# A change to a kernel

A Trainium2 kernel in raw Bass. Each change is traced through the code before it is run; then its result is given, and at the end why.

## The inputs

From the reference program:

~~~python
D_MODEL = 1024
BATCH = 1
SEQ = 256
DEPTH = 1
D_CONV = D_MODEL
CONV_WIDTH = 3
N_HEADS = 16
HEAD_DIM = 64
D_ATTN = N_HEADS * HEAD_DIM
ATTN_PATTERNS = ((128, 1), (512, 4), (2048, 16))
QB = 128
IN_COLS = 4 * D_CONV + 4 * D_ATTN + 2 * D_MODEL
EPS = 1e-6
DEPTH_2 = 2
N_MEM = 256
MAIN_W = 3 * D_MODEL // 4
N_HEADS_2 = MAIN_W // HEAD_DIM
MEM_HEADS = 4
MEM_W = D_MODEL - MAIN_W
MEM_HEAD_DIM = MEM_W // MEM_HEADS
MIX_W = MAIN_W + MEM_W
NSA_KV_HEADS = 1
NSA_KV_W = NSA_KV_HEADS * HEAD_DIM
CMP_LEN = 32
CMP_STRIDE = 16
CMP_HIDDEN = 4 * HEAD_DIM
SLC_BLOCK = 64
SLC_TOPK = 16
WINDOW = 512
NSA_Q_CHUNK = 64
FORCE_SCORE = 1.0e4
MOBA_BLOCK = 256
MOBA_TOPK = 3
MOBA_Q_CHUNK = 8
REL_BUCKETS = 32
REL_MAX_DIST = 128
D_FF = 2816
CONV_W = 3
N_A = DEPTH_2 // 2
N_B = DEPTH_2 - N_A
ALPHA = (2.0 * DEPTH_2) ** 0.25
BETA = (8.0 * DEPTH_2) ** -0.25
LN_EPS = 1e-5
NEG_INF = -1e30
TINY = 1e-30
A_IN = sum(A_IN_SIZES)
B_IN_SIZES = (MAIN_W, MEM_W)
B_IN = sum(B_IN_SIZES)
def setup_inputs(seed=0):
    out = dict(first_inputs(seed))
    for name, value in second_inputs(seed + 1).items():
        if name != "x":
            out[name + "_2"] = value
    return out
def setup_inputs(seed=0):
    import zlib
    import numpy as np
    out = dict(_drawn_inputs(seed))
    spreads = {}
    factors = {'norm_g': 3.77,
     'b_merge': 8.0,
     'final_g': 2.834,
     'a_cmp_pe_k_2': 8.0,
     'a_cmp_w1_k_2': 3.04,
     'a_cmp_w2_k_2': 3.168,
     'a_cmp_pe_v_2': 5.93,
     'a_w_mem_kv_2': 2.859,
     'b_w_mem_kv_2': 2.878,
     'ffn_conv_b_2': 8.0}
    for name, (base, spread) in spreads.items():
        noise = np.random.default_rng([zlib.crc32(name.encode()), seed]).standard_normal(out[name].shape)
        drawn = base * np.exp(spread * noise) if base else spread * noise
        out[name] = jnp.asarray(drawn.astype(out[name].dtype))
    for name, factor in factors.items():
        out[name] = (out[name] * factor).astype(out[name].dtype)
    return out
~~~

## The kernel

This version passes the check below. Parts that the changes do not touch are left out, as marked.

~~~python
from contextlib import ExitStack
import numpy as np
import concourse.bass as bass
from concourse import mybir
F32 = mybir.dt.float32
F32R = mybir.dt.float32r
BF16 = mybir.dt.bfloat16
ALU = mybir.AluOpType
ACT = mybir.ActivationFunctionType
AX = mybir.AxisListType
P = 128
T = 256
NT = T // P
D = 1024
KT = D // P
DH = 64
PAIRS1 = 8
PAIRS2 = 6
NCMP = 15
CMP_STRIDE, CMP_LEN = 16, 32
CMP = 16
FT = 2816 // P
EPS_RMS, EPS_LN = 1e-6, 1e-5
ALPHA = 4.0 ** 0.25
# ... lines 25 to 27 left out
BIASW = 384
RELW = 512
CAUSAL = P + T
RING = 3
PER1 = 9
B_FIRST = KT
B_MIX = B_FIRST + PAIRS1 * PER1
B_KM0 = B_MIX + 3 * KT
B_NSA = B_KM0 + 2
# ... lines 37 to 39 left out
B_KM = B_ROWS0 + KT
B_FFN0 = B_KM + 2
B_VM = B_FFN0 + 3 * FT
B_MOBA = B_VM + 2
B_QK = B_MOBA + PAIRS2
B_ROWS1 = B_QK + 2 * PAIRS2 + 2
B_FFN1 = B_ROWS1 + KT
N_BLOCKS = B_FFN1 + 3 * FT
QUERY_BLOCK = (0, 1, 3, 5, 6, 7)
FILL_BLOCK = (2, 4, 8, 9)
PAIR_BANK = (5, 6, 4, 5, 6, 4, 6, 6, 6, 6)
WARM_SETUP = 12
WARM_PAIR = 6
WARM_SCORES = 4
def cmp_block(n):
    return B_CMP + n + n // 2
def pair_at(n):
    return B_CMP + 3 * n + 2 if n < CMP_BLOCKS // 2 else B_CMP + CMP_BLOCKS + n
def slot_of(b):
    return b % RING
class Chain:
    def __init__(self, engine, sem, per=0):
        self.engine, self.sem, self.per, self.n, self.i = engine, sem, per, 0, 0
# ... lines 63 to 70 left out
def build_program(nc, a):
    ctx = ExitStack()
    with ctx:
# ... lines 74 to 77 left out
        bank = [ctx.enter_context(nc.psum_tensor(f"bank{n}", [P, 512], F32)) for n in range(4)]
# ... lines 79 to 82 left out
        wh = [sb(f"wh{n}", [P, KT, P], F32R) for n in range(RING)]
        wl = [sb(f"wl{n}", [P, KT, P], F32R) for n in range(RING)]
        x_tok = sb("x_tok", [P, NT, D])
        z = sb("z", [P, NT, D])
        xh = sb("xh", [P, KT, T], F32R)
        xl = sb("xl", [P, KT, T], F32R)
        gb = sb("gb", [P, 2, D])
        gbt = sb("gbt", [P, 10, KT])
# ... lines 91 to 95 left out
        memh = sb("memh", [P, KT, T], F32R)
        meml = sb("meml", [P, KT, T], F32R)
# ... lines 98 to 100 left out
        bias = sb("bias", [P, 2, BIASW])
# ... lines 102 to 142 left out
        xf = pt[:, :, :, :].rearrange("p b a (s t) -> p (b a s) t", s=2)
# ... lines 144 to 151 left out
        split_h, split_l, used = sem("split_h"), sem("split_l"), sem("used")
# ... lines 153 to 156 left out
        dchf = [sem("dve_ffn0"), sem("dve_ffn1")]
        rel_ps, rel_sb, rel_out = sem("rel_ps"), sem("rel_sb"), sem("rel_out")
        mem_in, mem_h, mem_l = sem("mem_in"), sem("mem_h"), sem("mem_l")
        out_done, seen = sem("out_done"), sem("scores_seen")
# ... lines 161 to 167 stand in the diff
            for nm in norms:
                S[nm, what] = one
        x_in, gb_in = [sem(f"x_in{t}") for t in range(NT)], sem("gb_in")
        def turned_x(nm, k):
            bk = bank[(0 if nm in ("n0", "n3") else 4) + k // 2]
            return bk[:, (k % 2) * T:(k % 2 + 1) * T]
        def norm_wait(engine, nm, what, count):
            before = norms.index(nm) - first_norm.get(what, 0)
            engine.wait_ge(S[nm, what], before * per_norm[what] + count)
        for ph in ("p1", "p3", "p5", "pm3", "pm5"):
            for what in ("s", "max", "exp", "prob", "turned", "pt_act", "pt_dve", "o", "oh", "ol"):
# ... lines 179 to 189 left out
        for what in ("blk", "blkh", "blkl", "hid_out", "hid_in", "hid", "w2", "cmp", "q", "gate", "gate_in",
                     "fill", "parts", "rg", "prob_pool"):
# ... lines 192 to 196 left out
        def _(sp):
# ... lines 198 to 202 left out
            sp.dma_start(gbt[:, :, :], a["gains_t"]).then_inc(gains_in, 16)
            for b in range(RING):
                load(b, slot_of(b))
# ... lines 206 to 216 left out
            for b in range(N_BLOCKS // RING * RING, N_BLOCKS):
                sp.wait_ge(split_l, b - RING + 1)
                load(b, slot_of(b))
            for t in range(NT):
                norm_wait(sp, "n5", "z", t + 1)
# ... lines 222 to 224 left out
        def _(pool):
# ... lines 226 to 228 left out
            pool.affine_select(out=ident[:, :], in_=ident[:, :], compare_op=ALU.not_equal, fill=1.0,
# ... lines 230 to 232 left out
            def rstd(nm, t, eps):
                norm_wait(pool, nm, "var", t + 1)
# ... lines 235 to 238 left out
            def load_gb(gain, shift):
                pool.dma_start(gb[:, 0, :], gain.partition_broadcast(P)).then_inc(gb_in, 16)
                if shift is not None:
                    pool.dma_start(gb[:, 1, :], shift.partition_broadcast(P)).then_inc(gb_in, 16)
            def tail(nm, shift):
                pool.wait_ge(gb_in, 16 + 32 * (norms.index(nm) - 1))
                for t in range(NT):
                    norm_wait(pool, nm, "z", t + 1)
                    last = pool.tensor_tensor(x_tok[:, t, :], z[:, t, :], gb[:, 0, :], ALU.mult)
                    if shift:
                        chain.link(last)
                        last = pool.tensor_tensor(x_tok[:, t, :], x_tok[:, t, :], gb[:, 1, :], ALU.add)
# ... lines 251 to 256 stand in the diff
            def alibi(i):
                if not isinstance(i, int) or i:
                    pool.wait_ge(S["p1", "max"], i * 4)
                pool.dma_start(bias[:, :, 0:T], a["alibi"][bass.ds(i, 1)].rearrange(
# ... lines 261 to 279 left out
            def relative(ph, i, per):
                if i > 0:
                    pool.wait_ge(S[ph, "max"], i * per)
                pool.dma_start(bias[:, :, :], skewed_rows(i)).then_inc(S[ph, "bias_in"], 16)
# ... lines 284 to 288 left out
            pool.tensor_tensor(meml[:, :, :], memf[:, :, :], memh[:, :, :].bitcast(F32), ALU.subtract
                               ).then_inc(mem_l, 1)
            for t in range(NT):
                rstd("n1", t, EPS_RMS)
            low_odd("n1")
            tail("n1", False)
            norm_wait(pool, "n1", "x", 2)
# ... lines 296 to 311 left out
            for nm, g, b, row in (("n2", "ln2_g_2", "ln2_b_2", 0),
                                  ("n3", "ln1_g_2", "ln1_b_2", 1),
                                  ("n4", "ln2_g_2", "ln2_b_2", 1)):
# ... lines 315 to 318 left out
                norm_wait(pool, nm, "x", 2)
                load_gb(a[g][row], a[b][row])
                if nm == "n3":
# ... lines 322 to 327 left out
        def _(act):
            chain = Chain(act, ach)
            def make_high(slot, loads):
                act.wait_ge(landed[slot], loads * 16)
                act.activation(wh[slot][:, :, :], raw[slot][:, :, :], ACT.Copy).then_inc(split_h, 1)
            def refill(i, b, per=RING):
                if isinstance(i, int) and b + per * i + RING >= N_BLOCKS:
                    return
                act.wait_ge(used, i * per + (b + 1))
                make_high(slot_of(b), i * (per // RING) + ((b + RING) // RING + 1))
            def norm_var(nm, centred):
                for t in range(NT):
                    norm_wait(act, nm, "mean" if centred else "sum", t + 1)
                    if t:
                        norm_wait(act, nm, "var", t)
                    act.activation(sq[:, :], (z if nm != "n0" else x_tok)[:, t, :], ACT.Square,
# ... lines 344 to 366 stand in the diff
                    cols = s384(t) if causal else slice(t * T, (t + 1) * T)
                    src = sc[:, branch, h, cols] if causal else bank[h][:, cols]
                    act.activation(to[:, branch, h, cols], src, ACT.Exp, bias=mx[:, c:c + 1], scale=-1.0,
                                   accum_out=den[:, c:c + 1]).then_inc(S[ph, "exp"], 1)
# ... lines 371 to 380 left out
            act.activation(bmh[:, :, :], bm[:, :, :], ACT.Copy, scale=0.5).then_inc(ach, 1)
# ... lines 382 to 385 left out
            act.wait_ge(used, B_FIRST)
            act.activation(v_all[:, 1, :], ysum[1][:, :], ACT.Copy).then_inc(v_up[0], 1)
            refill(0, KT - 1)
            def first(i):
                def made(p):
                    act.wait_ge(used, i * PER1 + (B_FIRST + p + 1))
# ... lines 392 to 394 left out
                act.activation(q_s[:, :], bank[0][:, 0:T], ACT.Copy, scale=-0.125
# ... lines 396 to 398 left out
                act.activation(k_s[:, :], bank[1][:, 0:T], ACT.Copy).then_inc(S["p1", "free_act"], 1)
                again(1)
                made(2)
                act.activation(t_a[:, :], bank[2][:, 0:T], ACT.Copy).then_inc(S["p1", "free_act"], 1)
# ... lines 403 to 410 left out
                act.wait_ge(S["p1", "turned"], i * 2 + 1)
                act.activation(pt[:, 0, 0, 0:CAUSAL], bank[5][:, 0:CAUSAL], ACT.Copy
                               ).then_inc(S["p1", "pt_act"], 1)
                made(5)
                act.activation(t_c[:, :], bank[2][:, 0:T], ACT.Tanh, scale=0.5).then_inc(S["p1", "tz"], 1)
                again(5)
                made(6)
                act.activation(t_d[:, :], bank[0][:, 0:T], ACT.Tanh, scale=0.5).then_inc(S["p1", "ta"], 1)
# ... lines 419 to 423 left out
                act.activation(gates[:, 0, bass.ds(i, 1), :], bank[1][:, 0:T].unsqueeze(1), ACT.Tanh,
                               scale=0.5, bias=bmh[:, 0, bass.ds(i, 1)]).then_inc(S["p1", "free_act"], 1)
# ... lines 426 to 430 left out
                act.activation(gates[:, 1, bass.ds(i, 1), :], bank[2][:, 0:T].unsqueeze(1), ACT.Tanh,
                               scale=0.5, bias=bmh[:, 1, bass.ds(i, 1)]).then_inc(S["p1", "free_act"], 1)
# ... lines 433 to 436 left out
            def merge(i, buf=0):
                act.wait_ge(S["p2", "m"], i + 1)
                act.activation(mh[:, buf, :], t_c[:, :], ACT.Copy, scale=0.5).then_inc(S["p2", "mh"], 1)
# ... lines 440 to 443 left out
            for n in range(2):
                part = slice(n * KT // 2, (n + 1) * KT // 2)
                act.activation(memh[:, part, :], memf[:, part, :], ACT.Copy).then_inc(mem_h, 1)
# ... lines 447 to 457 left out
            def memory_keys(b):
                act.wait_ge(used, b + 2)
                for n in range(2):
                    act.activation(km[:, n, :], bank[2 + n][:, 0:T], ACT.Copy).then_inc(kv_free, 1)
# ... lines 462 to 467 left out
            def pt_evac(ph, want, dst, src):
                act.wait_ge(S[ph, "turned"], want)
                act.activation(dst, src, ACT.Copy).then_inc(S[ph, "pt_act"], 1)
# ... lines 471 to 495 left out
            act.wait_ge(used, b + 1)
            refill(0, b)
            act.wait_ge(used, b + 2)
            act.activation(ks2[0:DH, CMP:], bank[1][0:DH, 0:T], ACT.Copy).then_inc(S["p3", "free_act"], 1)
            act.activation(ks2[DH:P, CMP:], bank[1][0:DH, 0:T], ACT.Copy).then_inc(S["p3", "free_act"], 1)
            act.activation(kw2[0:DH, :], bank[1][DH:P, 0:T], ACT.Copy).then_inc(S["p3", "free_act"], 1)
            act.activation(kw2[DH:P, :], bank[1][DH:P, 0:T], ACT.Copy).then_inc(S["p3", "free_act"], 1)
            act.wait_ge(S["p3", "blk"], 1)
            act.activation(blkh[:, :, :, :], blk[:, :, :, :], ACT.Copy).then_inc(S["p3", "blkh"], 1)
# ... lines 505 to 507 left out
            act.activation(t_c[:, 72:144], t_c[:, 0:72], ACT.Tanh, scale=0.5).then_inc(S["p3", "free_act"], 1)
            refill(0, b + 3)
            def queries(i):
                n = QUERY_BLOCK[i]
                act.wait_ge(used, pair_at(n) + 1)
# ... lines 513 to 527 left out
            act.activation(ks2[0:DH, 0:CMP], bank[3][0:DH, 128:144], ACT.Copy).then_inc(S["p3", "cmp"], 1)
            act.activation(ks2[DH:P, 0:CMP], bank[3][0:DH, 128:144], ACT.Copy).then_inc(S["p3", "cmp"], 1)
            act.activation(vc[:, :], bank[3][0:16, 192:256], ACT.Copy).then_inc(S["p3", "cmp"], 1)
# ... lines 531 to 534 left out
            def compressed_exps(i):
                act.wait_ge(S["p3", "max"], i * 12 + 12)
                for h in range(2):
                    for t in range(NT):
                        c = 8 + 2 * h + t
                        act.activation(prc[i % 2][:, h, t, 0:NCMP], scc[:, h, t, 0:NCMP], ACT.Exp,
                                       bias=mx[:, c:c + 1], scale=-1.0, accum_out=den[:, c:c + 1]
# ... lines 542 to 546 left out
            norm_wait(act, "n1", "x", 2)
# ... lines 548 to 573 left out
            def ffn(ph, layer, b0):
                def base(i):
                    act.activation(t_a[:, :], bank[0][:, 0:T], ACT.Identity,
                                   bias=convf[:, layer, bass.ds(i, 1), 3], scale=convf[:, layer, bass.ds(i, 1), 2]
# ... lines 578 to 581 left out
                def high(i, buf=0):
                    act.wait_ge(S[ph, "m"], i + 1)
                    act.activation(mh[:, buf, :], t_c[:, :], ACT.Copy).then_inc(S[ph, "mh"], 1)
                act.wait_ge(used, b0 + 1)
# ... lines 586 to 590 left out
                def body(i):
                    bb = b0 + 2
                    act.wait_ge(used, i * RING + (bb + 1))
# ... lines 594 to 599 left out
                    else:
                        refill(i, bb + 1)
                        act.wait_ge(used, i * RING + (bb + 3))
# ... lines 603 to 612 left out
            act.wait_ge(used, B_VM + 2)
# ... lines 614 to 617 left out
            act.wait_ge(used, B_QK)
            norm_wait(act, "n3", "x", 2)
            act.activation(v_all[:, 1, 0:512], bank[6][:, :], ACT.Copy).then_inc(v_up[1], 1)
            refill(0, B_QK - 1)
            def moba(i):
                b = B_QK + 2 * i
                act.wait_ge(used, b + 1)
                act.activation(q_s[:, :], bank[0][:, 0:T], ACT.Copy, scale=-0.125
                               ).then_inc(S["p5", "free_act"], 1)
                refill(0, b)
                act.wait_ge(used, b + 2)
                act.activation(k_s[:, :], bank[1][:, 0:T], ACT.Copy).then_inc(S["p5", "free_act"], 1)
# ... lines 630 to 640 left out
            for n in range(2):
                act.wait_ge(used, b + 1 + n)
                act.activation(qall[:, PAIRS2 + n, :], bank[n][:, 0:T], ACT.Copy, scale=-0.125
# ... lines 644 to 651 left out
            norm_var("n4", True)
            norm_high("n4", 6, 7)
            refill(0, B_FFN1 - 1)
            ffn("f1", 1, B_FFN1)
            norm_var("n5", True)
        @block.vector
        def _(dve):
            chain = Chain(dve, dch)
            def make_low(slot, count):
                dve.wait_ge(split_h, count)
                dve.tensor_tensor(wl[slot][:, :, :], raw[slot][:, :, :], wh[slot][:, :, :].bitcast(F32),
                                  ALU.subtract).then_inc(split_l, 1)
            def refill(i, b, per=RING):
                if isinstance(i, int) and b + per * i + RING >= N_BLOCKS:
                    return
                make_low(slot_of(b), i * per + (b + RING + 1))
            def low(dst, src, high, s):
                dve.tensor_tensor(dst, src, high, ALU.subtract).then_inc(s, 1)
            def norm_x(nm, g, b, between=None):
                def fetch(k):
                    norm_wait(dve, nm, "turned", k // 2 * 2 + 2)
                    ps = turned_x(nm, k)
                    if b is None:
                        dve.tensor_scalar(xf[:, k, :], ps, gbt[:, g, k:k + 1], None, ALU.mult
                                          ).then_inc(S[nm, "xf"], 1)
                    else:
                        dve.tensor_scalar(xf[:, k, :], ps, gbt[:, g, k:k + 1], gbt[:, b, k:k + 1],
                                          ALU.mult, ALU.add).then_inc(S[nm, "xf"], 1)
# ... lines 680 to 693 stand in the diff
                for t in range(NT):
                    if t == 0:
                        norm_wait(dve, nm, "half", 1)
                    else:
                        dve.wait_ge(used, last_block + 1)
                    ins = dve.scalar_tensor_tensor(out=z[:, t, :], in0=x_tok[:, t, :], scalar=alpha,
                                                   in1=ysum[t][:, :], op0=ALU.mult, op1=ALU.add,
                                                   accum_out=st[:, t:t + 1])
                    if centred:
                        chain.link(ins)
                        dve.tensor_scalar(st[:, 4 + t:5 + t], st[:, t:t + 1], -1.0 / D, None,
# ... lines 705 to 710 stand in the diff
                        norm_wait(dve, nm, "mean", t + 1)
                        dve.scalar_tensor_tensor(out=x_tok[:, t, :], in0=z[:, t, :], scalar=st[:, 4 + t:5 + t],
                                                 in1=gb[:, 0, :], op0=ALU.add, op1=ALU.mult
                                                 ).then_inc(S[nm, "off"], 1)
                    for t in range(NT):
                        norm_wait(dve, nm, "off", t + 1)
                        norm_wait(dve, nm, "rstd", t + 1)
                        dve.scalar_tensor_tensor(out=x_tok[:, t, :], in0=x_tok[:, t, :],
                                                 scalar=st[:, 10 + t:11 + t], in1=gb[:, 1, :],
                                                 op0=ALU.mult, op1=ALU.add).then_inc(S[nm, "z"], 1)
                    return
                for t in range(NT):
                    norm_wait(dve, nm, "rstd", t + 1)
                    if centred:
                        norm_wait(dve, nm, "mean", t + 1)
                        dve.tensor_scalar(z[:, t, :], z[:, t, :], st[:, 4 + t:5 + t],
                                          st[:, 10 + t:11 + t], ALU.add, ALU.mult).then_inc(S[nm, "z"], 1)
                    else:
                        norm_wait(dve, nm, "sum", t + 1)
                        dve.tensor_scalar(z[:, t, :], z[:, t, :], st[:, 10 + t:11 + t], None,
                                          ALU.mult).then_inc(S[nm, "z"], 1)
                    if t == NT - 1:
                        for b in fill:
                            refill(0, b)
            def score_min(ph, branch, h, src, guard, lead=0, turned=True):
                dve.sem_inc(seen, 1)
                for t in range(NT):
                    c = branch * 4 + h * 2 + t
                    keys = slice(P, T) if t == 0 else slice(0, T)
                    add = bias[:, h, keys]
                    if turned:
                        add = bias[:, h, BIASW - keys.stop:BIASW - keys.start][:, ::-1]
# ... lines 743 to 761 left out
            for t in range(NT):
                norm_wait(dve, "n0", "rstd", t + 1)
# ... lines 764 to 771 left out
            dve.wait_ge(used, B_FIRST)
# ... lines 773 to 777 left out
            def first(i):
                def made(p):
                    dve.wait_ge(used, i * PER1 + (B_FIRST + p + 1))
# ... lines 781 to 811 left out
                dve.wait_ge(S["p1", "turned"], i * 2 + 2)
# ... lines 813 to 843 left out
            def part_c(i, b):
                dve.wait_ge(used, b)
# ... lines 846 to 850 left out
            def part_a(i, b, buf=0):
                dve.wait_ge(used, b)
# ... lines 853 to 863 left out
            part_c(0, B_MIX + 1)
            refill(0, B_MIX)
            part_a(0, B_MIX + 2)
            refill(0, B_MIX + 1)
            with dve.Fori(0, KT - 2) as i:
                part_c(i + 1, i * RING + (B_MIX + 3))
                refill(i, B_MIX + 2)
                refill(i, B_MIX + 3)
                part_a(i + 1, i * RING + (B_MIX + 5))
                refill(i, B_MIX + 4)
            part_c(KT - 1, B_KM0 - 3)
# ... lines 875 to 882 stand in the diff
                for h in range(2):
                    dve.wait_ge(S[ph, "s"], 2 * j + h + 1)
                    dve.tensor_reduce(mx[:, 2 * h:2 * h + 2],
                                      bank[h][:, :].rearrange("p (t c) -> p t c", t=NT), AX.X, ALU.min
# ... lines 887 to 892 left out
            def finish(ph, r0):
                def transposed(j):
                    dve.wait_ge(S[ph, "turned"], 2 * j + 2)
# ... lines 896 to 898 left out
                refill(0, r0)
                refill(0, r0 + 1)
                if ph != "pm3":
                    transposed(0)
                refill(0, r0 + 2)
                o_low(ph, 0, PAIRS2, 2)
                memory_softmax(ph, 1)
                memory_probs(ph, 1)
                refill(0, r0 + 3)
                refill(0, r0 + 4)
# ... lines 909 to 915 stand in the diff
            for s in range(2):
                for par in range(2):
                    src = bank[0][s * DH:(s + 1) * DH, 0:T].rearrange("p (n l) -> p l n", l=16)
                    for lo in range(2):
# ... lines 920 to 931 left out
            dve.wait_ge(used, b + 4)
# ... lines 933 to 940 left out
            def filler(i):
                n = FILL_BLOCK[i]
                bk = bank[PAIR_BANK[n]]
                dve.wait_ge(used, pair_at(n) + 1)
                if i < 2:
                    dve.tensor_scalar(qall[:, PAIRS2 + i, :], bk[:, 0:T], -0.125, None, ALU.mult
                                      ).then_inc(S["p3", "fill"], 1)
                elif i == 3:
                    dve.tensor_copy(vm[:, :, :], bk[:, :].rearrange("p (t c) -> p t c", t=NT)
                                    ).then_inc(S["p3", "fill"], 1)
                refill(0, pair_at(n))
            def branch_mins(i):
# ... lines 953 to 957 left out
                for h in range(2):
                    for t in range(NT):
# ... lines 960 to 962 left out
                        dve.tensor_tensor_reduce(
                            scc[:, h, t, 0:NCMP], bank[h][:, (CMP + P) * t:(CMP + P) * t + NCMP],
                            bias[:, h, last_at:BIASW - first_key:CMP_STRIDE][:, ::-1],
# ... lines 966 to 981 left out
            for n in range(4):
                refill(0, cmp_block(2 * n))
                if n == 3:
                    dve.wait_ge(used, cmp_block(2 * n + 1) + 1)
# ... lines 986 to 998 left out
            def nsa(i):
# ... lines 1000 to 1004 left out
                for h in range(2):
                    dve.wait_ge(S["p3", "turned"], i * 5 + (3 + h))
# ... lines 1007 to 1010 left out
                dve.wait_ge(S["p3", "turned"], i * 5 + 5)
# ... lines 1012 to 1018 left out
                    refill(0, pair_at(QUERY_BLOCK[i + 4]))
                elif i < 4:
                    filler(i)
                o_low("p3", i, i, 7)
# ... lines 1023 to 1029 stand in the diff
                cf = Chain(dve, dchf[layer], 1)
                def taps(i):
                    cf.begin(i)
                    dve.wait_ge(S[ph, "base"], i + 1)
# ... lines 1034 to 1040 left out
                def gated(i, b, buf=0):
                    dve.wait_ge(used, b)
# ... lines 1043 to 1047 left out
                refill(0, b0)
                gated(0, b0 + 2)
                refill(0, b0 + 1)
                def body(i):
                    taps(i + 1)
                    refill(i, b0 + 2)
                    if isinstance(i, int):
                        gated(i + 1, i * RING + (b0 + 4), 1)
                        refill(i, b0 + 3)
# ... lines 1057 to 1068 stand in the diff
                refill(0, B_MOBA + n)
            dve.wait_ge(used, B_QK)
            norm_wait(dve, "n3", "x", 2)
            dve.tensor_copy(v_all[:, 0, 0:512], bank[5][:, :]).then_inc(v_up[1], 1)
# ... lines 1073 to 1075 left out
            def moba(i):
                b = B_QK + 2 * i
                refill(0, b)
                if i:
                    dve.wait_ge(S["p5", "turned"], 2 * i)
# ... lines 1081 to 1096 left out
            dve.wait_ge(S["p5", "turned"], 2 * PAIRS2)
            dve.tensor_copy(pt[:, 0, 1, 0:CAUSAL], bank[6][:, 0:CAUSAL]).then_inc(S["p5", "pt_dve"], 1)
            memory_softmax("pm5", 0)
            refill(0, B_ROWS1 - 1)
# ... lines 1101 to 1107 stand in the diff
            norm_sum("n5", N_BLOCKS - 1, ALPHA, True, "n4")
        @block.tensor
        def _(pe):
            def stationary(slot, out, mov_h, mov_l):
                for k in range(KT):
                    pe.matmul(out, wh[slot][:, k, :], mov_h(k), start=k == 0, stop=False)
                    pe.matmul(out, wh[slot][:, k, :], mov_l(k), start=False, stop=False)
                    last = pe.matmul(out, wl[slot][:, k, :], mov_h(k), start=False, stop=k == KT - 1)
                last.then_inc(used, 1)
# ... lines 1117 to 1130 stand in the diff
                    for j in range(KT // 2):
                        k = part * KT // 2 + j
                        th, tl = sh[:, k, t * P:(t + 1) * P], sl[:, k, t * P:(t + 1) * P]
                        hw = wh[slot][:, 2 * j:2 * j + 2, :].rearrange("p k c -> p (k c)")
                        lw = wl[slot][:, 2 * j:2 * j + 2, :].rearrange("p k c -> p (k c)")
                        pe.matmul(out, th, hw, start=k == 0 and t == 0, stop=False)
                        pe.matmul(out, th, lw, start=False, stop=False)
                        last = pe.matmul(out, tl, hw, start=False, stop=k == KT - 1 and t == NT - 1)
                last.then_inc(used, 1)
            def x_ready(nm):
                def wait(k):
                    norm_wait(pe, nm, "xl_pool" if k % 2 else "xl_dve", k // 2 + 1)
                return wait
            def row(slot, th, tl, start, stop, half=None, bank7_read=None):
                for t in range(NT):
                    for n in range(2):
                        out = bank[4 + 2 * t + n][:, :]
                        if bank7_read is not None and t == n == 1:
                            pe.wait_ge(*bank7_read)
                        hw = wh[slot][:, 4 * n:4 * n + 4, :].rearrange("p k c -> p (k c)")
                        lw = wl[slot][:, 4 * n:4 * n + 4, :].rearrange("p k c -> p (k c)")
                        pe.matmul(out, th[:, t * P:(t + 1) * P], hw, start=start, stop=False)
                        pe.matmul(out, th[:, t * P:(t + 1) * P], lw, start=False, stop=False)
                        last = pe.matmul(out, tl[:, t * P:(t + 1) * P], hw, start=False, stop=stop)
                    if t == 0 and half is not None:
                        last.then_inc(half, 1)
                last.then_inc(used, 1)
            def ready(b):
                pe.wait_ge(split_l, b)
            def xm(k):
                return xh[:, k, :]
            def xml(k):
                return xl[:, k, :]
            def turn_x(nm, t):
                norm_wait(pe, nm, "z", t + 1)
                for k in range(KT):
                    ins = pe.transpose(turned_x(nm, k)[:, t * P:(t + 1) * P], z[:, t, k * P:(k + 1) * P], ident[:, :])
                    if t == NT - 1:
                        ins.then_inc(S[nm, "turned"], 1)
            def scores(outs, q, k, s, lead=0):
                for t in range(NT):
                    cols = slice(s384(t).start + lead * t, s384(t).stop + lead * (t + 1))
                    for h in range(2):
                        r = slice(h * DH, (h + 1) * DH)
                        last = pe.matmul(outs[h][:, cols], q[r, t * P:(t + 1) * P], k[r, 0:lead + (t + 1) * P],
                                         start=True, stop=True)
                        if t == NT - 1:
                            last.then_inc(s, 1)
            def turn_p(out, p, s):
                for c in range(3):
                    last = pe.transpose(out[:, c * P:(c + 1) * P], p[:, c * P:(c + 1) * P], ident[:, :])
                last.then_inc(s, 1)
# ... lines 1183 to 1204 left out
            def first(i):
# ... lines 1206 to 1208 left out
                for p, (kind, free, per, count) in enumerate(plan):
                    ready(i * PER1 + (B_FIRST + p + 1))
                    pe.wait_ge(free, i * per + count)
                    stationary(slot_of(B_FIRST + p), bank[p % 3][:, 0:T], xm, xml)
# ... lines 1213 to 1217 left out
                    if kind == "zc":
                        for h in range(2):
                            pe.wait_ge(S["p1", "prob"], i * 4 + (2 * h + 2))
                            turn_p(bank[5 + h], pr[:, 0, h, :], S["p1", "turned"])
# ... lines 1222 to 1238 left out
            ready(B_MIX + 1)
            mix(0, slot_of(B_MIX), bank[0])
            ready(B_MIX + 2)
            mix(1, slot_of(B_MIX + 1), bank[1])
            with pe.Fori(0, KT - 2) as i:
                ready(i * RING + (B_MIX + 3))
                pe.wait_ge(S["p2", "free_a"], i + 1)
                mix(0, slot_of(B_MIX + 2), bank[0])
                ready(i * RING + (B_MIX + 4))
                pe.wait_ge(S["p2", "ml"], i + 1)
                row(slot_of(B_MIX + 3), mh[:, 0, :], ml[:, 0, :], False, False)
                ready(i * RING + (B_MIX + 5))
                mix(1, slot_of(B_MIX + 4), bank[1])
            ready(B_KM0 - 3)
            pe.wait_ge(S["p2", "free_a"], KT - 1)
            mix(0, slot_of(B_KM0 - 4), bank[0])
            ready(B_KM0 - 2)
            pe.wait_ge(S["p2", "ml"], KT - 1)
            mix(1, slot_of(B_KM0 - 3), bank[1])
            ready(B_KM0 - 1)
            row(slot_of(B_KM0 - 2), mh[:, 0, :], ml[:, 0, :], False, False)
            ready(B_KM0)
# ... lines 1261 to 1270 stand in the diff
            fa, fd = S["p3", "free_act"], S["p3", "free_dve"]
            two_stationary(b, "n1")
            pe.wait_ge(kv_free, 2)
            for n in range(2):
                ready(b + n + 3)
                wide(slot_of(b + n + 2), n, bank[2], xh, xl)
            pe.wait_ge(S["p3", "blkl"], 1)
            def compress(n):
                s, q = n // 4, n % 4
                out = bank[3][0:16, s * T:(s + 1) * T]
                ready(cmp_block(n) + 1)
                sl = slot_of(cmp_block(n))
                for j in range(4):
                    l2 = 4 * q + j
                    hw = wh[sl][:, 2 * j:2 * j + 2, :].rearrange("p k c -> p (k c)")
                    lw = wl[sl][:, 2 * j:2 * j + 2, :].rearrange("p k c -> p (k c)")
                    pe.matmul(out, blkh[:, s, l2, :], hw, start=l2 == 0, stop=False)
                    pe.matmul(out, blkh[:, s, l2, :], lw, start=False, stop=False)
                    last = pe.matmul(out, blkl[:, s, l2, :], hw, start=False, stop=l2 == 15)
                last.then_inc(used, 1)
            def pair_block(n):
                ready(pair_at(n) + 1)
                bk = bank[PAIR_BANK[n]]
                if n >= 8:
                    wide(slot_of(pair_at(n)), n - 8, bk, memh, meml)
                else:
                    stationary(slot_of(pair_at(n)), bk[:, 0:T], xm, xml)
# ... lines 1298 to 1304 left out
            for s in range(2):
                for hf in range(2):
                    n = 2 * s + hf
                    last = pe.transpose(bank[3][:, n * 16:(n + 1) * 16], hid_rows[:, n * P:(n + 1) * P],
                                        ident[0:16, 0:16])
            last.then_inc(S["p3", "hid_in"], 1)
# ... lines 1311 to 1316 left out
            for hf in range(2):
                last = pe.matmul(bank[3][0:16, 192:256], hid[:, 1, hf, :], w2[:, 1, hf, :],
                                 start=hf == 0, stop=hf == 1)
            last.then_inc(S["p3", "w2"], 1)
# ... lines 1321 to 1339 left out
            pe.wait_ge(S["p3", "fill"], 1)
            pair_block(5)
            def memory_scores(ph, j):
                for t in range(NT):
                    for h in range(2):
                        r = slice(h * DH, (h + 1) * DH)
                        last = pe.matmul(bank[h][:, t * T:(t + 1) * T],
                                         qall[r, PAIRS2 + j, t * P:(t + 1) * P], km[r, j, :],
                                         start=True, stop=True)
                        if t == NT - 1:
                            last.then_inc(S[ph, "s"], 1)
            def nsa(i):
                if i + 1 < PAIRS2:
                    pair_scores(i + 1)
                else:
                    pe.wait_ge(S["p3", "max"], 12 * PAIRS2)
                    pe.wait_ge(S["p3", "fill"], 1)
# ... lines 1357 to 1360 left out
                if i == 0:
                    pe.wait_ge(S["p3", "fill"], 2)
# ... lines 1363 to 1366 left out
                else:
                    pe.wait_ge(S["p3", "fill"], 3)
# ... lines 1369 to 1375 left out
                for h in range(2):
                    for t in range(NT):
                        last = pe.transpose(bank[4][0:NCMP, h * T + t * P:h * T + (t + 1) * P],
                                            prc[i % 2][:, h, t, 0:NCMP], ident[:, :])
                last.then_inc(S["p3", "turned"], 1)
# ... lines 1381 to 1388 left out
                for h in range(2):
                    last = pv(h, lambda t: v_s[:, t, DH:P], pt[:, 1, h, :], False, True)
                last.then_inc(S["p3", "o"], 1)
            for i in range(PAIRS2):
                nsa(i)
            def memory_turn(ph, j):
                for h in range(2):
                    pe.wait_ge(S[ph, "prob"], 4 * j + 2 * h + 2)
                    for kk in range(NT):
                        for t in range(NT):
                            last = pe.transpose(bank[2 + h][:, (kk * NT + t) * P:(kk * NT + t + 1) * P],
                                                pr[:, 0, h, t * T + kk * P:t * T + (kk + 1) * P], ident[:, :])
                    last.then_inc(S[ph, "turned"], 1)
            def memory_out(ph, j):
                for h in range(2):
# ... lines 1404 to 1406 left out
                    for kk in range(NT):
                        last = pe.matmul(bank[2][h * DH:(h + 1) * DH, 0:T],
                                         vm[:, kk, j * P + h * DH:j * P + (h + 1) * DH],
                                         pt[:, 0, h, kk * T:(kk + 1) * T], start=kk == 0, stop=kk == 1)
                last.then_inc(S[ph, "o"], 1)
            def finish(ph, main, r0, half):
                def rows(*ks):
                    for k in ks:
                        ready(r0 + k + 1)
                        row(slot_of(r0 + k), oh[:, k, :], ol[:, k, :], k == 0, k == KT - 1,
# ... lines 1417 to 1434 left out
            pe.wait_ge(S["p3", "fill"], 3)
            finish("pm3", "p3", B_ROWS0, S["n2", "half"])
            memory_keys(B_KM, "n2")
            def ffn(ph, b0, nm):
                two_stationary(b0, nm)
                open_banks()
                with pe.Fori(0, FT - 2) as i:
                    ready(i * RING + (b0 + 3))
                    pe.wait_ge(S[ph, "free_a"], i + 1)
                    stationary(slot_of(b0 + 2), bank[0][:, 0:T], xm, xml)
                    ready(i * RING + (b0 + 4))
                    pe.wait_ge(S[ph, "ml"], i + 1)
                    row(slot_of(b0 + 3), mh[:, 0, :], ml[:, 0, :], False, False)
                    ready(i * RING + (b0 + 5))
                    stationary(slot_of(b0 + 4), bank[1][:, 0:T], xm, xml)
                b = b0 + 3 * FT - 4
                ready(b + 1)
                pe.wait_ge(S[ph, "free_a"], FT - 1)
                stationary(slot_of(b), bank[0][:, 0:T], xm, xml)
                ready(b + 2)
                pe.wait_ge(S[ph, "ml"], FT - 1)
                stationary(slot_of(b + 1), bank[1][:, 0:T], xm, xml)
                ready(b + 3)
                row(slot_of(b + 2), mh[:, 0, :], ml[:, 0, :], False, False)
                ready(b + 4)
                pe.wait_ge(S[ph, "ml"], FT)
# ... lines 1461 to 1470 stand in the diff
                for j in range(2):
                    k = 2 * n + j
                    x_ready("n3")(k)
                    hw = wh[slot_of(b)][:, 4 * j:4 * j + 4, :].rearrange("p k c -> p (k c)")
                    lw = wl[slot_of(b)][:, 4 * j:4 * j + 4, :].rearrange("p k c -> p (k c)")
                    for t in range(NT):
                        tok = slice(t * P, (t + 1) * P)
                        pe.matmul(bank[5 + t][:, :], xh[:, k, tok], hw, start=k == 0, stop=False)
                        pe.matmul(bank[5 + t][:, :], xh[:, k, tok], lw, start=False, stop=False)
                        last = pe.matmul(bank[5 + t][:, :], xl[:, k, tok], hw, start=False, stop=k == KT - 1)
                last.then_inc(used, 1)
            for n in range(2):
                b = B_MOBA + 4 + n
                ready(b + 1)
                wide(slot_of(b), n, bank[7], xh, xl)
            fa, fd = S["p5", "free_act"], S["p5", "free_dve"]
            def moba_turn(i):
                for h in range(2):
                    pe.wait_ge(S["p5", "prob"], i * 4 + (2 * h + 2))
                    turn_p(bank[5 + h], pr[:, 0, h, :], S["p5", "turned"])
            def moba_out(i):
# ... lines 1492 to 1495 left out
                for h in range(2):
                    last = pv(h, values(i, h), pt[:, 0, h, :], True, True)
                last.then_inc(S["p5", "o"], 1)
            def moba(i):
                b = B_QK + 2 * i
                for n in range(2):
                    ready(b + n + 1)
                    if i:
                        pe.wait_ge(fa, 2 * i - 1 + n)
                    stationary(slot_of(b + n), bank[n][:, 0:T], xm, xml)
# ... lines 1506 to 1517 left out
            for n in range(2):
                ready(b + n + 1)
# ... lines 1520 to 1533 left out
def _stream(v):
# ... lines 1535 to 1565 left out
    def wide(w):
        t = _columns(w, 0, T)
        return [t[:, n * 4:(n + 1) * 4] for n in range(t.shape[1] // 4)]
# ... lines 1569 to 1576 left out
    fill = [_columns(aw, qm), _columns(aw, qm + P)] + wide(kv_a[:, T:2 * T])
# ... lines 1578 to 1580 left out
        add(fill[FILL_BLOCK.index(n)] if n in FILL_BLOCK else _columns(aw, QUERY_BLOCK.index(n) * P))
# ... lines 1582 to 1666 left out
~~~

## The check

Each version is built for the chip and then run in the instruction-level simulator with its race detector on. The run must end, and the outputs must be finite and agree with the reference within bounds. A version can fail by a data race, a semaphore race, a deadlock, NaN or inf, wrong values, a read of memory that it has not written, or a refusal by the build. The simulator fills memory that was never written with NaN and refuses most reads of bytes that still belong to an earlier tile.

## Change 1, to the kernel above

~~~diff
--- before.py
+++ after.py
@@ -161,7 +161,7 @@
         S = {}
         norms = ["n0", "n1", "n2", "n3", "n4", "n5"]
         per_norm = {"sum": 2, "mean": 2, "var": 2, "rstd": 2, "z": 2, "x": 2, "half": 1, "off": 2,
-                    "turned": KT, "xf": 6, "xf_act": 2, "xh": KT, "xl_dve": 4, "xl_pool": 4}
+                    "turned": KT, "xf": KT, "xh": KT, "xl_dve": 4, "xl_pool": 4}
         first_norm = {"sum": 1, "mean": 2, "x": 1, "half": 1, "off": 5}
         for what in per_norm:
             one = sem(f"norm_{what}")
@@ -251,6 +251,7 @@
                     last.then_inc(S[nm, "x"], 1)
             def low_odd(nm):
                 for k in range(1, KT, 2):
+                    norm_wait(pool, nm, "xf", k + 1)
                     norm_wait(pool, nm, "xh", k + 1)
                     pool.tensor_tensor(xl[:, k, :], xf[:, k, :], xh[:, k, :].bitcast(F32), ALU.subtract
                                        ).then_inc(S[nm, "xl_pool"], 1)
@@ -344,23 +345,10 @@
                                    bias=st[:, 4 + t:5 + t] if centred else 0.0,
                                    accum_out=st[:, 6 + t:7 + t]).then_inc(S[nm, "var"], 1)
             def norm_high(nm, g, b):
-                def high(k):
-                    if k < 6:
-                        norm_wait(act, nm, "xf", k + 1)
-                    else:
-                        norm_wait(act, nm, "xf_act", k - 5)
-                    act.activation(xh[:, k, :], xf[:, k, :], ACT.Copy).then_inc(S[nm, "xh"], 1)
-                for k in range(4):
-                    high(k)
-                norm_wait(act, nm, "turned", KT)
-                for k in (6, 7):
-                    if k == 7:
-                        high(4)
-                    act.activation(xf[:, k, :], turned_x(nm, k), ACT.Identity,
-                                   scale=gbt[:, g, k:k + 1], bias=0.0 if b is None else gbt[:, b, k:k + 1]
-                                   ).then_inc(S[nm, "xf_act"], 1)
-                for k in range(5, KT):
-                    high(k)
+                for k in range(KT):
+                    norm_wait(act, nm, "turned", k // 2 * 2 + 2)
+                    act.activation(xh[:, k, :], turned_x(nm, k), ACT.Identity, scale=gbt[:, g, k:k + 1],
+                                   bias=0.0 if b is None else gbt[:, b, k:k + 1]).then_inc(S[nm, "xh"], 1)
             def exps(ph, branch, h, causal=True, to=pr):
                 for t in range(NT):
                     c = branch * 4 + h * 2 + t
@@ -680,14 +668,13 @@
                 def low_even(k):
                     norm_wait(dve, nm, "xh", k + 1)
                     low(xl[:, k, :], xf[:, k, :], xh[:, k, :].bitcast(F32), S[nm, "xl_dve"])
-                for k in range(0, 6, 2):
+                for k in range(0, KT, 2):
                     fetch(k)
                     fetch(k + 1)
                     low_even(k)
                     if k == 0 and between is not None:
                         between()
-                low_even(6)
-            def norm_sum(nm, last_block, alpha, centred, x_from, fill=()):
+            def norm_sum(nm, last_block, alpha, centred, x_from, fill=(), soon=None):
                 fill = list(fill)
                 if x_from:
                     norm_wait(dve, x_from, "x", 2)
@@ -705,6 +692,8 @@
                                           ALU.mult).then_inc(S[nm, "mean"], 1)
                     else:
                         ins.then_inc(S[nm, "sum"], 1)
+                if soon is not None:
+                    refill(0, soon)
                 if nm == "n5":
                     dve.wait_ge(gb_in, 16 + 32 * 4)
                     for t in range(NT):
@@ -875,8 +864,7 @@
             refill(KT - 2, B_MIX + 2)
             part_a(KT - 1, B_KM0 - 2, 1)
             refill(KT - 2, B_MIX + 3)
-            refill(KT - 2, B_MIX + 4)
-            norm_sum("n1", B_KM0 - 1, 1.0, False, None, fill=[B_KM0 - 1, B_KM0])
+            norm_sum("n1", B_KM0 - 1, 1.0, False, None, fill=[B_KM0 - 1, B_KM0], soon=B_KM0 - 2)
             norm_x("n1", 1, None)
             refill(0, B_KM0 + 1)
             def memory_softmax(ph, j):
@@ -909,7 +897,6 @@
                 transposed(1)
                 refill(0, r0 + 5)
                 o_low(ph, 1, PAIRS2 + 1, 2)
-                refill(0, r0 + 6)
             b = B_NSA
             dve.wait_ge(used, b + 1)
             chain.link(dve.memset(blk[:, :, :, :], 0.0))
@@ -1023,7 +1010,7 @@
             for i in range(PAIRS2):
                 nsa(i)
             finish("pm3", B_ROWS0)
-            norm_sum("n2", B_KM - 1, ALPHA, True, "n1", fill=[B_KM - 1, B_KM])
+            norm_sum("n2", B_KM - 1, ALPHA, True, "n1", fill=[B_KM - 1, B_KM], soon=B_KM - 2)
             norm_x("n2", 2, 3)
             refill(0, B_KM + 1)
             def ffn(ph, layer, b0):
@@ -1057,12 +1044,12 @@
                     else:
                         refill(i, b0 + 3)
                         gated(i + 1, i * RING + (b0 + 5))
-                    refill(i, b0 + 4)
+                        refill(i, b0 + 4)
                 with dve.Fori(0, FT - 2) as i:
                     body(i)
                 body(FT - 2)
             ffn("f0", 0, B_FFN0)
-            norm_sum("n3", B_VM - 1, ALPHA, True, "n2", fill=[B_VM - 1, B_VM])
+            norm_sum("n3", B_VM - 1, ALPHA, True, "n2", fill=[B_VM - 1, B_VM], soon=B_VM - 2)
             norm_x("n3", 4, 5)
             refill(0, B_VM + 1)
             for n in range(PAIRS2 - 1):
@@ -1101,7 +1088,7 @@
             o_low("p5", PAIRS2 - 1, PAIRS2 - 1, 7)
             memory_probs("pm5", 0)
             finish("pm5", B_ROWS1)
-            norm_sum("n4", B_FFN1 - 1, ALPHA, True, "n3")
+            norm_sum("n4", B_FFN1 - 1, ALPHA, True, "n3", soon=B_FFN1 - 2)
             norm_x("n4", 6, 7)
             refill(0, B_FFN1 - 1)
             ffn("f1", 1, B_FFN1)
@@ -1117,14 +1104,17 @@
             def two_stationary(b, nm):
                 ready(b + 2)
                 for k in range(KT):
-                    x_ready(nm)(k)
+                    norm_wait(pe, nm, "xh", k + 1)
                     for n in range(2):
                         out, s = bank[n][:, 0:T], slot_of(b + n)
                         pe.matmul(out, wh[s][:, k, :], xh[:, k, :], start=k == 0, stop=False)
-                        pe.matmul(out, wh[s][:, k, :], xl[:, k, :], start=False, stop=False)
-                        last = pe.matmul(out, wl[s][:, k, :], xh[:, k, :], start=False, stop=k == KT - 1)
-                        if k == KT - 1:
-                            last.then_inc(used, 1)
+                        pe.matmul(out, wl[s][:, k, :], xh[:, k, :], start=False, stop=False)
+                for n in range(2):
+                    for k in range(KT):
+                        x_ready(nm)(k)
+                        last = pe.matmul(bank[n][:, 0:T], wh[slot_of(b + n)][:, k, :], xl[:, k, :],
+                                         start=False, stop=k == KT - 1)
+                    last.then_inc(used, 1)
             def wide(slot, part, bk, sh, sl):
                 for t in range(NT):
                     out = bk[:, t * T:(t + 1) * T]
@@ -1261,10 +1251,13 @@
             pe.wait_ge(S["p2", "ml"], KT)
             row(slot_of(B_KM0 - 1), mh[:, 1, :], ml[:, 1, :], False, True, S["n1", "half"])
             def memory_keys(b, nm):
-                for n in range(2):
+                def keys(n):
                     ready(b + n + 1)
                     stationary(slot_of(b + n), bank[2 + n][:, 0:T], lambda k: memh[:, k, :], lambda k: meml[:, k, :])
-                    turn_x(nm, n)
+                keys(0)
+                turn_x(nm, 0)
+                turn_x(nm, 1)
+                keys(1)
             pe.wait_ge(mem_l, 1)
             memory_keys(B_KM0, "n1")
             b = B_NSA
@@ -1461,10 +1454,12 @@
                 row(slot_of(b + 3), mh[:, 1, :], ml[:, 1, :], False, True, S["n3", "half"])
             ffn("f0", B_FFN0, "n2")
             norm_wait(pe, "n3", "mean", 1)
-            for n in range(2):
-                ready(B_VM + n + 1)
-                wide(slot_of(B_VM + n), n, bank[4], memh, meml)
-                turn_x("n3", n)
+            ready(B_VM + 1)
+            wide(slot_of(B_VM), 0, bank[4], memh, meml)
+            turn_x("n3", 0)
+            turn_x("n3", 1)
+            ready(B_VM + 2)
+            wide(slot_of(B_VM + 1), 1, bank[4], memh, meml)
             for n in range(4):
                 b = B_MOBA + n
                 ready(b + 1)
~~~

### Trace

1. The diff, hunk by hunk.
 - `per_norm`: "xf" becomes KT = 8, and "xf_act" goes.
 - `low_odd` (Pool): gains a wait on "xf".
 - `norm_high` (ACT): writes `xh` straight from PSUM `turned_x` for k = 0..7, no longer from `xf`. The ACT writes of `xf` 6 and 7 go.
 - `norm_x` (DVE): loop to k = 6, so DVE writes all eight `xf` slices.
 - `norm_sum`: `soon` refill after the sums. The matching refills go from the mix tail, `finish` and the last FFN body, and the n1 to n4 calls pass `soon`.
 - `two_stationary` (PE): terms in `xh` first, then terms in `xl`, on banks 0 and 1.
 - `memory_keys` and the B_VM pair: both `turn_x` calls now stand between the two blocks.

2. Counts. "xf" is incremented once per `fetch`, and the loop `range(0, KT, 2)` makes fetches 0..7, so 8 per norm. `norm_wait` multiplies earlier norms by `per_norm` = 8, so thresholds for n1 are 8 + k + 1. "xh" has 8 increments, "xl_dve" has 4 (k = 0, 2, 4, 6) and "xl_pool" has 4. These agree.

3. Is each moved refill the same block, in the same order?
 - Mix: `refill(KT - 2, B_MIX + 4)` names B_MIX + 22 = B_KM0 - 2, which is `soon`.
 - `finish`: r0 + 6 = B_KM - 2 for B_ROWS0, and B_FFN1 - 2 for B_ROWS1.
 - FFN: b0 + 4 + 3(FT - 2) = b0 + 3FT - 2 = B_VM - 2. For f1 it is N_BLOCKS - 2, where `refill` returned at once, so n5 needs none.
 The next refill in each case is the moved block + 1, so `split_l` stays in order.

4. Can `soon` deadlock? For n1 it makes block B_KM0 + 1. The sum for t = 1 waits `used` for block B_KM0 - 1, whose PE row needs `ready(B_KM0)`, meaning lows only through B_KM0 - 1, made by the refill of B_KM0 - 4. PE needs block B_KM0 + 1 only at `keys(1)`, after `turn_x`. The old DVE code awaited the same `split_h` value before the sums, so ACT reaches that high without any sum. For n4, `ready(B_FFN1 + 2)` needs lows through B_FFN1 + 1, which `soon` supplies. This closes.

5. Do the moved transposes hang? `fill` follows z(1) and needs `used` = B_KM0 + 1, from `keys(0)`, which waits only for earlier lows. `turn_x` needs z, which is incremented before `fill`. `keys(1)` uses bank 3, while n1 and n2 transposes use banks 4 to 7. For n3 the transposes use banks 0 to 3 and `wide` uses bank 4. No cycle appears.

6. `two_stationary`: for each bank the first matmul has start at k = 0, and every later one accumulates. Bank 0 and bank 1 are separate banks, so interleaving does not clear the other group. The last matmul of each bank has stop at k = 7 and raises `used`, in block order. The products are the same three. `xl` is awaited through `x_ready` in the first n pass. This closes.

7. The new ACT operands: a PSUM read, an `xh` SBUF write, and scale and bias as `[P,1]` slices, as the old code gave for slices 6 and 7. They are legal. A difference of rounding between ACT's result and DVE's `xf` falls into `xl`, because `xl` is `xf` minus the actual `xh`. The numbers stay sound if the reads are ordered.

8. Are ACT and DVE kept apart in PSUM? ACT `high` for k waits
 `norm_wait(act, nm, "turned", k // 2 * 2 + 2)`
 and DVE `fetch(k)` waits the same threshold, then reads the same `turned_x(nm, k)`. For n1 and k = 0 both start when "turned" reaches 8 + 2, and both read bank 4, columns 0:256, all partitions. Previously ACT read slices 6 and 7 (bank 7), and DVE read slices 0 to 5 (banks 4 to 6). Nothing printed now orders ACT's read of slice k against DVE's. The Trainium skill's PSUM page says two engines on one bank and quadrant collide, reads against reads included. DVE's low step waits "xh" of k, yet that comes after `fetch(k)` and `fetch(k + 1)`. So the overlap is open on the chip. Whether the check's detector counts two reads is not settled by the printed lines.

9. Who orders the read of `xf` in the low steps? Pool is covered by its new line `norm_wait(pool, nm, "xf", k + 1)`. On DVE:
 `dve.tensor_scalar(xf[:, k, :], ps, ...).then_inc(S[nm, "xf"], 1)`
 then `fetch(k + 1)`, then `low_even`:
 `norm_wait(dve, nm, "xh", k + 1)`
 `low(xl[:, k, :], xf[:, k, :], xh[:, k, :].bitcast(F32), ...)`.
 In the old code "xh" implied "xf", because ACT's `high(k)` waited `norm_wait(act, nm, "xf", k + 1)` before its copy (for slice 6, ACT itself wrote `xf` and waited "xf_act"). So DVE's read was fenced by a completion semaphore.

10. The same chain now, for n0, k = 0: PE raises "turned" to 2. ACT computes `xh[0]` from PSUM and raises "xh" to 1, having waited for nothing of DVE's. DVE issues fetch 0, fetch 1 and waits "xh" >= 1, which may already hold. It then reads `xf[0]`. No DVE line waits on "xf", and "turned" comes from PE transposes that do not depend on `xf`. Middle trip k = 2: same with "turned" 4 and "xh" 3. Last, k = 6: "turned" 8, "xh" 7, again no "xf".

11. Does issue order on DVE close it? The Trainium skill's VectorE page says the DRAIN does not make a same-engine read after write safe. It reports that one intervening op removed the stale read in its measurement, and `fetch(k + 1)` is such an op, so silicon might still give right data. That is no semaphore order, though. The kernel itself fences equal cases: in `norm_sum` both "off" writes are issued and then `norm_wait(dve, nm, "off", t + 1)` precedes the read for t = 0, although t = 1's op lies between. Here the write and read of `xf[:, k, :]` have no ordering edge, on every schedule and at every even k.

12. Write-after-read spots: `xh` rewrites follow PE transposes that come after PE's earlier uses of `xh`. `xf` slices 6 and 7 overlay `pt`, and DVE writes them after "turned", behind the earlier PE reads. These close.

13. Weighing: counts, refills and PE order hold. The DVE read of `xf` after its own unfenced write is structural and is met first, in n0. The shared bank read by ACT and DVE is a second unordered access. Both are unordered accesses to memory. The forecast is that the race detector reports a data race.

Verdict before the run: it fails with a data race (chance of passing: 10 in 100).

### Result

The version failed with a data race.

~~~text
PsumBankConflict: PSUM bank conflict (core 0): Activation READ(bank0) and the earlier DVE READ(bank0) both use PSUM bank 0, partitions 0-31, and nothing orders them: the earlier instruction is DVE instruction #10 and engine Activation is only synchronized with DVE instructions through #7.
Prior Instruction I-1467 : DVE TensorScalarPtr wait:S[norm_turned]>=2 out=[dt.float32@sb_pt_set+256:[[2048, 128], [1, 256]]] in=[dt.float32@bank0_set+256:[[512, 128], [1, 256]], dt.float32@sb_gbt_set+1:[[80, 128], [1, 1]]] op0=AluOpType.mult reverse0=False op1=AluOpType.bypass reverse1=False apply_transpose=False is_tensor_scalar_addr=False is_scalar_tensor_tensor=False is_tensor_tensor_scan=False negate_second_output=False  update:S[norm_xf]++1
Current Instruction I-396 : ACT Activation wait:S[norm_turned]>=2 out=[dt.float32r@sb_xh_set:[[2048, 128], [1, 256]]] in=[dt.float32@bank0_set:[[512, 128], [1, 256]], 0, dt.float32@sb_gbt_set:[[80, 128], [1, 1]], 0] func=ActivationFunctionType.Identity  update:S[norm_xh]++1
~~~

## Trying a fix

Step 8 found it: `fetch(1)` on DVE (`bank0_set+256`, #10) and ACT's k = 0 read of `bank0_set` both wait `norm_turned` >= 2, while ACT knows DVE only through #7. The repair can order them or separate them by bank. It also fences the `xf` read of steps 9 to 11.

~~~diff
--- before.py
+++ after.py
@@ -659,4 +659,5 @@
                 def fetch(k):
                     norm_wait(dve, nm, "turned", k // 2 * 2 + 2)
+                    norm_wait(dve, nm, "xh", k // 2 * 2 + 2)
                     ps = turned_x(nm, k)
                     if b is None:
@@ -667,4 +668,5 @@
                                           ALU.mult, ALU.add).then_inc(S[nm, "xf"], 1)
                 def low_even(k):
+                    norm_wait(dve, nm, "xf", k + 1)
                     norm_wait(dve, nm, "xh", k + 1)
                     low(xl[:, k, :], xf[:, k, :], xh[:, k, :].bitcast(F32), S[nm, "xl_dve"])
~~~

Each bank holds slices k and k + 1, and "xh" at k // 2 * 2 + 2 proves that ACT has finished both before DVE reads either. ACT waits only for "turned" there, so no cycle forms. The "xf" wait counts DVE's own earlier fetch and reaches 8 per norm. The remaining risk is a second fault hidden in left-out lines, such as the reuse of banks or of `xf` over `pt`. Chance of passing: 80 in 100.

The patched version passed the check.

The run confirms that the patched version passes the check; it was not run on a chip. The patch cures the bank conflict by order and not by separate banks: DVE enters a bank only after ACT's two reads there, while ACT may already read the next bank. The forecast's "reaches 8 per norm" holds for the "xf" count; the new wait in `low_even` asks for 7 at most, at k = 6. That wait was not tested alone, so the run does not prove it necessary.

## Why change 1 failed

The deciding rule comes from the message, and the Trainium skill's PSUM page states it too: two engines on one bank and quadrant collide, reads against reads included, even at disjoint columns. Before the change the banks kept these lines apart: for n0, DVE read slices 0 to 5 in banks 0 to 2, and ACT read slices 6 and 7 in bank 3. A chip would be harmed where the reads overlap, since colliding readers mostly get wrong data.

The trace in hindsight. Step 8 holds the reported cause. It worked n1 and bank 4; the conflict was reported in n0, with the same pattern. Its open doubt, whether two reads count, is settled: they do.

Step 13 is false where it says that the `xf` read "is met first, in n0". The reported conflict is the bank one, which step 13 put second.

The `xf` gap of steps 9 to 11 is there in the code: no wait on "xf" stands before DVE's own read in `low_even`. The message does not name it, and no run tested it alone. The patched version closes it.

Step 12 rested partly on left-out lines for `pt`. The counts of steps 2 to 4 recompute.

To carry over. When a change lets two different engines access one PSUM bank and quadrant, at whatever columns and whether they read or write, check that semaphores order the one access after the other. A wait that both readers share on the TensorE producer does not order the two reads.
